# A change to a kernel

A Trainium2 kernel in raw Bass. Each change is traced through the code before it is run; then its result is given, and at the end why.

## The inputs

From the reference program:

~~~python
D_MODEL = 1024
BATCH = 1
SEQ = 256
DEPTH = 2
MIX_WIDTH = D_MODEL
N_MIXERS = 4
GROUP_WIDTH = MIX_WIDTH // N_MIXERS
N_GROUP_HEADS = 4
HEAD_DIM = GROUP_WIDTH // N_GROUP_HEADS
SHORT_CONV_WIDTH = 3
CHUNK = 128
IDX_HEADS = 4
IDX_DIM = 64
TOPK_MAX = 256
CONF_CONV_WIDTH = 31
Q_BLOCK = 128
ROPE_THETA = 10000.0
FFN_HIDDEN = -(-8 * D_MODEL // (3 * 256)) * 256
NORM_EPS = 1e-6
LN_EPS = 1e-5
NEG = -1e30
SPLIT_SIZES = (GROUP_WIDTH, GROUP_WIDTH, GROUP_WIDTH,
               GROUP_WIDTH, GROUP_WIDTH,
               GROUP_WIDTH, GROUP_WIDTH, GROUP_WIDTH,
               IDX_HEADS * IDX_DIM, IDX_DIM, IDX_HEADS,
               GROUP_WIDTH, GROUP_WIDTH)
IN_COLS = sum(SPLIT_SIZES)
DEPTH_2 = 1
GRID_W = 64
CTX_LEN = 256
D_MIX = D_MODEL
D_MLSTM = D_MIX // 2
MLSTM_HEADS = 4
MLSTM_DH = D_MLSTM // MLSTM_HEADS
QKV_BLOCK = 4
N_QKV_BLOCKS = D_MLSTM // QKV_BLOCK
CONV_K = 3
D_FOURIER = D_MIX - D_MLSTM
FOURIER_GROUPS = 4
D_IN_PROJ = 2 * D_MLSTM + D_FOURIER
def setup_inputs(seed=0):
    out = dict(first_inputs(seed))
    for name, value in second_inputs(seed + 1).items():
        if name != "x":
            out[name + "_2"] = value
    return out
def setup_inputs(seed=0):
    import zlib
    import numpy as np
    out = dict(_drawn_inputs(seed))
    spreads = {}
    factors = {'gmlp_ln_b': 3.81,
     'b_conf': 3.083,
     'g_post_ffn_2': 4.79,
     'mlstm_norm_w_2': 2.848,
     'b_router_group_2': 2.685,
     'b_router_expert_2': 5.661}
    for name, (base, spread) in spreads.items():
        noise = np.random.default_rng([zlib.crc32(name.encode()), seed]).standard_normal(out[name].shape)
        drawn = base * np.exp(spread * noise) if base else spread * noise
        out[name] = jnp.asarray(drawn.astype(out[name].dtype))
    for name, factor in factors.items():
        out[name] = (out[name] * factor).astype(out[name].dtype)
    return out
~~~

## The kernel

This version passes the check below. Parts that the changes do not touch are left out, as marked.

~~~python
from contextlib import ExitStack
import numpy as np
import concourse.bass as bass
from concourse import mybir
F32, F32R, I32 = mybir.dt.float32, mybir.dt.float32r, mybir.dt.int32
ALU = mybir.AluOpType
ACT = mybir.ActivationFunctionType
AX = mybir.AxisListType
P = 128
T = 256
NT = T // P
D = 1024
KD = D // P
# ... lines 14 to 29 left out
DH = MW // MH
NMOD = 6
ADA = 6
NE, EPG, NG = 16, 4, 4
DE = 512
QUAD = 4
# ... lines 36 to 53 left out
K_RANK = K_DFT + NT * 2 * T
K_SLOT = K_RANK + NE
K_BEFORE = K_SLOT + P
K_ONES = K_BEFORE + P
# ... lines 58 to 68 stand in the diff
N_SCRATCH = 13400
class Banks:
    def __init__(self):
        self.count, self.at = [0] * 8, {}
# ... lines 73 to 92 left out
def second_banks():
# ... lines 94 to 97 left out
    for s in range(4):
        b.add(s, f"gate{s}")
# ... lines 100 to 131 left out
    for n in range(4):
        b.add(4 + n, f"t2{n}")
# ... lines 134 to 150 left out
class Results:
# ... lines 152 to 161 left out
    def ready(self, eng, name, i=0):
        bank, n = self.index(name, i)
        eng.wait_ge(self.filled[bank], n + 1)
    def moved(self, ins, name):
        ins.then_inc(self.drained[self.plan.at[name][0]], 1)
# ... lines 167 to 171 left out
def f32(ap):
    return ap.bitcast(F32)
# ... lines 174 to 177 left out
        self.eng, self.sem, self.base, self.n = eng, sem, base, 0
# ... lines 179 to 186 left out
def build(nc, a, out):
    ctx = ExitStack()
    with ctx:
# ... lines 190 to 195 left out
        def sem(name):
            return ctx.enter_context(nc.semaphore(name))
# ... lines 198 to 201 left out
        const = sb("const", [P, N_CONST])
# ... lines 203 to 276 left out
        w_l = rounded_place("w_l", "m", 0, 4, 4096)
# ... lines 278 to 298 left out
        modc = again.take(4, KD, 2)
# ... lines 300 to 306 left out
        t1, t2, t3, t4 = (again.take(NT) for _ in range(4))
# ... lines 308 to 321 left out
        w_h = rounded_place("w_h", "blocks_w", 0, 3, 4096)
        xn_h, xn_l = rounded_place("xn_h", "hC", 0, NT, D), rounded_place("xn_l", "hT", 0, NT, D)
        choice = rounded_place("choice", "scratch", 0, 2, NT, 2 * P)
        choice_t = rounded_place("choice_t", "scratch", ft_at, QUAD, T)
        hidden = const[:, K_COS:K_COS + DE]
        aT2 = rounded_place("aT2", "const", K_COS + DE, 2, 4, P)
# ... lines 328 to 334 left out
        xm_h, z_h, u_h = rest_flat[:, 8192:12288], rest_flat[:, 0:4096], w_l[:, 0, :]
        h_rt = Region(scratch, N_SCRATCH, ctx_at).take(KD, T)
# ... lines 337 to 354 left out
        ada_l = [w_l[:, n, :] for n in range(4)] + [rest_flat[:, 8192:12288], rest_flat[:, 4096:8192]]
# ... lines 356 to 381 left out
        w2_hi, w2_lo, w2_first, h2_rounded, h2_ready = (sem("w2_hi"), sem("w2_lo"), sem("w2_first"), sem("h2_rounded"),
                                                        sem("h2_ready"))
# ... lines 384 to 396 stand in the diff
        xg_moved, xg_rounded, hidden_rounded = sem("xg_moved"), sem("xg_rounded"), sem("hidden_rounded")
        slot_ready, y_rounded, y_zero = sem("slot_ready"), sem("y_rounded"), sem("y_zero")
# ... lines 399 to 403 left out
        sec = Results(filled, drained, SEC, [DEPTH * n for n in LAY.count])
        B1, B0 = NFB // 2, (NFB + 1) // 2
        @block.sync
        def _(sp):
            for t in range(NT):
                sp.dma_start(x[:, t, :], a["x"][t * P:(t + 1) * P, :]).then_inc(x_in, 16)
            sp.dma_start(const[:, :], a["const"]).then_inc(const_in, 16)
            with sp.Fori(0, DEPTH) as l:
                res = layer_results(l)
                def w_in(name):
                    return a["w_in"][bass.ds(l, 1), :, IN_AT[name]:IN_AT[name] + KD * IN_COLS[name]]\
# ... lines 415 to 484 left out
            def load(src, c, q, after=True):
                if after:
                    i, kind = divmod(c - 4, 3)
                    sec.ready(sp, ("eG", "eU", "eD1")[kind], 2 * (QUAD * q + i))
# ... lines 489 to 512 left out
        def _(pe):
# ... lines 514 to 526 left out
            with pe.Fori(0, DEPTH) as l:
                res = layer_results(l)
                def to(job):
                    return bank[LAY.at[job][0]]
# ... lines 531 to 654 left out
                def out_proj(ks, first, last):
                    for n in range(4):
# ... lines 657 to 660 left out
                        for k in ks:
                            tok, o = slice(t * P, (t + 1) * P), (k % 4) * D + c * 512
                            pairs.append(((y_h[:, k, tok], y_l[:, k, tok]),
                                          (w_l[:, 2 + k // 4, o:o + 512], w_l[:, k // 4, o:o + 512])))
# ... lines 665 to 741 left out
            def to(job):
                return bank[SEC.at[job][0]]
# ... lines 744 to 759 left out
            for n, row in enumerate((0, 1, 3, 4)):
                for k in range(KD):
                    ins = pe.transpose(to("modT")[:, 2 * (KD * n + k):2 * (KD * n + k) + 2],
                                       modrow[:, row * D + k * P:row * D + (k + 1) * P], ident[0:2, 0:2])
            sec.done(ins, "modT")
            def gate(q):
                pe.wait_ge(gate_rows, q + 1)
                for n in (2 * q, 2 * q + 1):
                    o = (2 + 3 * q) * D + (n % 2) * 512
                    sec.room(pe, f"gate{n}")
                    sec.done(pe.matmul(bank[n][:, :], ident[0:2, 0:1].to_broadcast([2, P]), modrow[:, o:o + 512],
                                       start=True, stop=True), f"gate{n}")
            def transposes2(name, ready, rows):
                for t in range(NT):
                    pe.wait_ge(xn_ready, ready + t)
                    for n in range(4):
# ... lines 776 to 779 left out
                            ins = pe.transpose(to(f"{name}{n}")[:, k * T + t * P:k * T + (t + 1) * P],
                                               rows[:, t, c:c + P], ident)
                        if t == NT - 1:
# ... lines 783 to 790 stand in the diff
            wh, wl = columns(0, xm_h)
            pe.wait_ge(w2_first, 2)
            pe.wait_ge(w2_lo, 2)
            for q, (hh, hl) in enumerate(((hc_h, h_l), (h1_h, hl_l))):
                for j in range(MH):
                    at = slice(j * P, (j + 1) * P)
# ... lines 797 to 808 left out
            for q in range(2):
                sec.room(pe, f"z{q}")
                for g in range(2):
                    at = slice((2 * q + g) * P, (2 * q + g + 1) * P)
# ... lines 813 to 839 left out
            for t in range(NT):
                tok = slice(t * P, (t + 1) * P)
# ... lines 842 to 929 left out
            transposes2("t2", XN + 5, xn2)
            for n in range(4):
                sec.arrived(pe, f"t2{n}")
            pe.wait_ge(router_in, 32)
            for t in range(NT):
                sec.room(pe, f"rt{t}")
                sec.done(chain(to(f"rt{t}")[:, 0:NG + NE], [(h_rt[:, k, t * P:(t + 1) * P], w_rt[:, k, :]) for k in range(KD)]),
# ... lines 937 to 939 left out
            before, ones = const[:, K_BEFORE:K_BEFORE + P], const[:, K_ONES:K_ONES + P]
# ... lines 941 to 943 left out
            def gather(bank_, side, c):
                for kk in range(2):
                    k = 2 * c + kk
                    pairs = [(xn_p[:, t, k * P:(k + 1) * P], choice[:, side, t, :]) for t in range(NT) for xn_p in (xn_h, xn_l)]
# ... lines 948 to 950 left out
            def transposed_choice(bank_, side, n, i):
                for t in range(NT):
                    ins = pe.matmul(bank_[:, t * (P + 2):(t + 1) * (P + 2)], choice[:, side, t, n * P:(n + 1) * P],
# ... lines 954 to 966 left out
            def expert_pass(q, i, final=False):
                p, side = QUAD * q + i, i // 2
                more = not (final and i >= 2)
                for kind, name in enumerate(("eG", "eU")):
                    pe.wait_ge(lo_ready, 12 * p + 4 * kind + 4)
                    if kind == 0 and i % 2 == 0:
                        pe.wait_ge(xg_ready, 4 * (2 * q + side) + 4)
                    sec.room(pe, name, 2 * p)
                    o = (3 * i + kind) % 4
                    wh, wl = (v.rearrange("p (k n) -> p k n", k=KD) for v in (w_h[:, kind, :], w_l[:, o, :]))
                    xs = [xg[:, side, part, :, (i % 2) * P:(i % 2 + 1) * P] for part in range(2)]
                    sec.done(split_chain(to(name)[:, :], [((xs[0][:, k, :], xs[1][:, k, :]), (wh[:, k, :], wl[:, k, :]))
                                                          for k in range(KD)]), name)
                if more:
                    if i % 2 == 0:
                        pe.wait_ge(choice_ready, 2 * q + side + 2)
                    sec.room(pe, "e7", 10 * q + PIECES[i][0])
                    sec.done(gather(to("e7"), 1 - side, 2 * (i % 2)), "e7")
# ... lines 985 to 996 left out
                if more:
                    sec.room(pe, "e7", 10 * q + PIECES[i][1])
                    sec.done(gather(to("e7"), 1 - side, 2 * (i % 2) + 1), "e7")
                pe.wait_ge(lo_ready, 12 * p + 12)
                sec.arrived(pe, "e6", 6 * q + HIDDEN_T[i])
                o = (3 * i + 2) % 4
                for c, name in enumerate(("eD0", "eD1")):
                    sec.room(pe, name, 2 * p)
                    pairs = []
                    for j in range(4):
                        at = slice(j * D + c * 512, j * D + (c + 1) * 512)
                        pairs.append(((aT2[:, 0, j, :], aT2[:, 1, j, :]), (w_h[:, 2, at], w_l[:, o, at])))
                    sec.done(split_chain(to(name)[:, :], pairs), name)
                if more and i % 2:
                    for n, (name, at) in enumerate((("e6", 6 * q + CHOSEN_T6[i]), ("e7", 10 * q + CHOSEN_T7[i]))):
                        sec.room(pe, name, at)
                        sec.done(transposed_choice(to(name), 1 - side, n, (i + 1 + n) % QUAD), name)
            pe.wait_ge(choice_ready, 1)
# ... lines 1015 to 1025 stand in the diff
            pe.wait_ge(table_ready, 1)
            with pe.If(pe.value_load(table_i[0:1, OVER:OVER + 1], min_val=0, max_val=OVER) > 0):
                for i in range(QUAD):
# ... lines 1029 to 1033 left out
        def _(act):
            act.wait_ge(x_in, 16 * NT)
            with act.Fori(0, DEPTH) as l:
                res = layer_results(l)
                def to(job):
                    return bank[LAY.at[job][0]]
                def copy(job, dst, src, func=ACT.Copy, last=True):
                    ins = act.activation(dst, src, func)
                    if last:
                        res.moved(ins, job)
# ... lines 1044 to 1047 left out
                def rounded_first(dst, src):
                    for n in range(4):
                        at = slice(n * 1024, (n + 1) * 1024)
                        act.activation(dst[:, at], src[:, at], ACT.Copy).then_inc(w1_hi, 1)
                def rounded_in(dst, src, subs):
                    for n in subs:
                        at = slice(n * 1024, (n + 1) * 1024)
                        act.activation(dst[:, at], src[:, at], ACT.Copy).then_inc(in_hi, 1)
# ... lines 1056 to 1058 left out
                for n in range(4):
                    t, b = n // 2, n % 2
                    part = (slice(None), slice(4 * b, 4 * b + 4), slice(t * P, (t + 1) * P))
# ... lines 1062 to 1088 left out
                rounded_in(w_l[:, 2, :], m[:, 3, :], range(4))
# ... lines 1090 to 1099 left out
                for s in range(2):
                    act.wait_ge(m_in[s], 32 * l + 32)
                    rounded_in(w_l[:, 2 + s, :], m[:, s, :], range(4))
# ... lines 1103 to 1118 left out
                res.moved(ins, "cnT")
# ... lines 1120 to 1125 left out
                def rounded(slot, r, subs):
# ... lines 1127 to 1130 left out
                    for n in subs:
                        at = slice(n * SUB, (n + 1) * SUB)
                        act.activation(fw_h[:, 1 - slot, at], blocks_w[:, slot, at], ACT.Copy).then_inc(ffn_hi, 1)
                for job, dst in (("pT0", pT0), ("pT1a", pT1[:, 0]), ("pT1b", pT1[:, 1])):
                    res.ready(act, job)
                    copy(job, dst, to(job)[:, :].rearrange("p (h q) -> p h q", h=H))
# ... lines 1137 to 1142 left out
                for n in range(4):
                    t, b = n // 2, n % 2
                    res.arrived(act, f"tx2_{t}{b}")
                    part = (slice(None), slice(4 * b, 4 * b + 4), slice(t * P, (t + 1) * P))
# ... lines 1147 to 1158 left out
            def to(job):
                return bank[SEC.at[job][0]]
            def copy(job, dst, src):
                sec.ready(act, job)
                sec.moved(act.activation(dst, src, ACT.Copy), job)
            act.wait_ge(prm2_in, 16)
            act.activation(cs.rearrange("p k r -> p r k"), prm2[:, C2_C:C2_C + 2 * KD].rearrange("p (r k) -> p r k", r=2),
                           ACT.Silu).then_inc(silu_c, 1)
            def rounded_chunk(i, s):
                act.wait_ge(ada_in[s], 16 * before_ada[s] + 16 * i + 16)
                for j in range(4):
                    at = slice(j * 1024, (j + 1) * 1024)
# ... lines 1171 to 1188 left out
            def rounded_columns(s, high):
                act.wait_ge(m_in[s], (M01, M01, M23)[s] + 16)
                for j in range(4):
                    at = slice(j * 1024, (j + 1) * 1024)
                    act.activation(high[:, at], m[:, s, at], ACT.Copy).then_inc(w2_hi, 1)
            sec.ready(act, "ada4", 1)
            rounded_columns(0, xm_h)
            def gate(q):
# ... lines 1197 to 1207 stand in the diff
                        ins = act.activation(dst[:, f, :], to(f"{name}{n}")[:, k * T:(k + 1) * T], ACT.Identity,
                                             scale=modc[:, kind + 1, f, row:row + 1], bias=modc[:, kind, f, row:row + 1])
                    sec.moved(ins, f"{name}{n}")
                    if high is not None and n:
                        if n == 1:
                            sec.ready(act, f"{name}3")
                        rounded_rows(n - 1)
                if high is not None:
# ... lines 1216 to 1222 stand in the diff
            act.wait_ge(zeros_ready, 1)
            for j in range(MH):
                copy(f"xm{j}", xmp[:, j, :, 1:1 + CTX], to(f"xm{j}")[:, :].rearrange("p (s t) -> p s t", s=2))
            for q in range(2):
                sec.ready(act, f"z{q}")
                sec.moved(act.activation(szT[:, 2 * q:2 * q + 2, :], to(f"z{q}")[:, :].rearrange("p (g t) -> p g t", g=2),
# ... lines 1229 to 1239 left out
            sec.moved(act.activation(gf[0:ROWS, :], to("gates")[64:64 + ROWS, :], ACT.Copy), "gates")
# ... lines 1241 to 1254 left out
            sec.moved(act.activation(emn, to("rT")[:, 4 * ROWS:6 * ROWS].rearrange("p (t r) -> p t r", t=NT), ACT.Exp,
# ... lines 1256 to 1258 left out
            for h in range(MH):
# ... lines 1260 to 1266 left out
                sec.moved(ins, f"rb{h}")
            for p in range(2):
# ... lines 1269 to 1273 left out
                sec.moved(ins, f"hT{p}")
# ... lines 1275 to 1277 left out
                    act.activation(xn2[:, n // 2, (n % 2) * 512:(n % 2 + 1) * 512], bank[n][:, :], ACT.Square,
                                   accum_out=ss[:, n:n + 1]).then_inc(ss_ready, 1)
            result_squares("wo")
# ... lines 1281 to 1287 stand in the diff
                    at = slice(j * 1024, (j + 1) * 1024)
                    act.activation(w_h[:, c % 3, at], m[:, c % 4, at], ACT.Copy).then_inc(hi_ready, 1)
            for c in range(2):
                rounded(0, c)
            act.wait_ge(g_diff, 1)
            act.activation(ge, gd, ACT.Exp).then_inc(g_exp, 1)
            act.wait_ge(e_diff, 1)
            act.activation(t3, t3, ACT.Exp).then_inc(e_exp, 1)
            def gathered(name, side, c, n, at):
                sec.ready(act, name, at)
                for kk in range(2):
                    k = 2 * c + kk
                    ins = act.activation(xg_full[:, side, 1, k, :], to(name)[:, kk * T:(kk + 1) * T], ACT.Identity,
                                         scale=modc[:, 3, k, 0:1], bias=modc[:, 2, k, 0:1])
                    if kk == 0:
                        ins.then_inc(xg_moved, 1)
                sec.moved(ins, name)
            def rounded_tokens(name, side, c, n, at):
                act.wait_ge(xg_moved, n + 1)
                sec.arrived(act, name, at)
                act.activation(xg[:, side, 0, 2 * c:2 * c + 2, :], xg_full[:, side, 1, 2 * c:2 * c + 2, :], ACT.Copy)\
                    .then_inc(xg_rounded, 1)
            def choices(name, i, n):
                act.wait_ge(slot_ready, n + 1)
                sec.moved(act.activation(choice_t[:, i, :].rearrange("p (t q) -> p t q", t=NT),
                                         to(name)[:, 0:2 * (P + 4)].rearrange("p (t c) -> p t c", t=NT)[:, :, 0:P], ACT.Copy),
                          name)
            def expert_pass(q, i, final=False):
                p, side = QUAD * q + i, i // 2
# ... lines 1317 to 1319 left out
                sec.moved(act.activation(hidden, to("eG")[:, :], ACT.Silu), "eG")
# ... lines 1321 to 1323 left out
                for c in range(2):
                    tokens = "e7", 1 - side, 2 * (i % 2) + c, 2 * p + 4 + c, 10 * q + PIECES[i][c]
# ... lines 1326 to 1360 left out
        def _(dve):
            dve.memset(half[:, :], -0.5).then_inc(half_ready, 1)
            dve.wait_ge(const_in, 16)
            with dve.Fori(0, DEPTH) as l:
                res = layer_results(l)
                S = Steps(dve, dve_step, l * DVE_STEPS)
                def to(job):
                    return bank[LAY.at[job][0]]
# ... lines 1369 to 1374 left out
                def gained_piece(name, gain, dst, n):
# ... lines 1376 to 1379 left out
                    res.moved(dve.tensor_tensor(dst[:, 4 * b:4 * b + 4, t * P:(t + 1) * P],
                                                to(job)[:, :].rearrange("p (k q) -> p k q", k=4), g, ALU.mult), job)
                def rest_first(n0, s, high):
                    for n in (2, 3):
                        at = slice(n * 1024, (n + 1) * 1024)
                        dve.wait_ge(w1_hi, 12 * l + n0 + n + 1)
                        dve.tensor_tensor(w_l[:, s, at], m[:, s, at], f32(high[:, at]), ALU.subtract).then_inc(w1_lo, 1)
                def rest_of_h1(n):
                    t, b = n // 2, n % 2
                    part = (slice(None), slice(4 * b, 4 * b + 4), slice(t * P, (t + 1) * P))
                    dve.wait_ge(h1_rounded, 4 * l + n + 1)
                    dve.tensor_tensor(h1_l[part], hT[part], f32(h1_h[part]), ALU.subtract).then_inc(h1_ready, 1)
# ... lines 1392 to 1399 left out
                def rest_in(n0, slot_of, h_of, subs):
                    for i, n in enumerate(subs):
                        at = slice(n * 1024, (n + 1) * 1024)
                        dve.wait_ge(in_hi, IN_SUBS * l + n0 + i + 1)
                        dve.tensor_tensor(slot_of[0][:, at], slot_of[1][:, at], f32(h_of[:, at]), ALU.subtract).then_inc(in_lo, 1)
# ... lines 1405 to 1407 left out
                res.moved(dve.tensor_tensor(cpad[:, :, LONG - 1:], to("da")[:, :].rearrange("p (g t) -> p g t", g=2), sig,
# ... lines 1409 to 1459 left out
                for r in range(TOPK // 8):
# ... lines 1461 to 1479 left out
                    if r == 6:
                        dve.wait_ge(norm_rstd, 2 * l + 1)
                        for t in range(NT):
                            dve.tensor_scalar(zg[:, t, G:2 * G], zg[:, t, G:2 * G], bnag[:, t, 0:1], rstd[:, 2 + t:3 + t],
                                              ALU.subtract, ALU.mult).then_inc(v_norm, 1)
                    S.need(n)
                    settle(dve, passed)
                for t in range(NT):
                    dve.tensor_scalar(sel[t], work[t], TAKEN, 1.0, ALU.is_equal, ALU.subtract).then_inc(sel_ready, 1)
# ... lines 1489 to 1518 left out
                def rest_of_mix(g, n):
                    dve.wait_ge(mix_rounded, 4 * l + n)
                    part = (slice(None), slice(2 * g, 2 * g + 2), slice(None))
                    dve.tensor_tensor(y_l[part], yT[part], f32(y_h[part]), ALU.subtract).then_inc(mix_ready, 1)
# ... lines 1523 to 1567 left out
                def rest_of_h(n):
# ... lines 1569 to 1571 left out
                    dve.tensor_tensor(h_l[part], h_full[part], f32(h_h[part]), ALU.subtract).then_inc(h_ready, 1)
# ... lines 1573 to 1578 left out
                def ffn_hidden(j, i):
                    dve.wait_ge(silu_ready, 2 * NFB * l + 2 * i + j + 1)
                    dve.tensor_tensor(sga[:, j, :], sga[:, j, :], to(f"gu{j}")[:, T:2 * T], ALU.mult).then_inc(a_step, 1)
                    dve.wait_ge(a_step, 4 * (NFB * l + i) + 2 * j + 1)
                    dve.tensor_copy(a2[:, 0, j, :], sga[:, j, :]).then_inc(a_step, 1)
                    dve.wait_ge(a_step, 4 * (NFB * l + i) + 2 * j + 2)
# ... lines 1585 to 1596 left out
            def to(job):
                return bank[SEC.at[job][0]]
# ... lines 1599 to 1601 left out
            def normed(count, src, dst, o):
                for t in range(NT):
                    dve.wait_ge(rstd_ready, 4 * DEPTH + count + t + 1)
                    dve.tensor_scalar(dst[:, t, :], src[:, t, :], rstd[:, o + t:o + t + 1], None, ALU.mult).then_inc(xn_ready, 1)
            dve.wait_ge(silu_c, 1)
            dve.tensor_copy(cs2[:, 0], cs).then_inc(cs_ready, 1)
            dve.wait_ge(cs_ready, 1)
            dve.tensor_tensor(cs2[:, 1], cs, f32(cs2[:, 0]), ALU.subtract).then_inc(cs_ready, 1)
            def rest_of_chunk(i, s):
                for j in range(1, 4):
                    at = slice(j * 1024, (j + 1) * 1024)
                    dve.wait_ge(ada_hi, 4 * (ADA * i + s) + j + 1)
                    dve.tensor_tensor(ada_l[s][:, at], ada_w[s][:, at], f32(ada_h[s % 2][:, at]), ALU.subtract).then_inc(ada_lo, 1)
# ... lines 1615 to 1634 left out
            for q in range(2):
                part = modrow[:, (2 + 3 * q) * D:(3 + 3 * q) * D]
                dve.tensor_tensor(part, part, gpost[q], ALU.mult).then_inc(gate_rows, 1)
            copy("modT", modc.rearrange("p n k r -> p (n k r)"), to("modT")[:, 0:64])
            sec.arrived(dve, "modT")
            for kind, gain in ((1, C2_PREMIX), (3, C2_PREFFN)):
                S.then(dve.tensor_scalar(modc[:, kind], modc[:, kind], 1.0, None, ALU.add))
                ins = dve.tensor_tensor(modc[:, kind], modc[:, kind],
                                        prm2[:, gain:gain + KD].unsqueeze(2).to_broadcast([P, KD, 2]), ALU.mult)
                if kind == 1:
                    S.then(ins)
            ins.then_inc(mod_ready, 1)
# ... lines 1647 to 1649 left out
            def rest_of_columns(s, high, subs=range(4)):
                for j in subs:
                    at = slice(j * 1024, (j + 1) * 1024)
                    dve.wait_ge(w2_hi, 4 * s + j + 1)
                    dve.tensor_tensor(w_l[:, s, at], m[:, s, at], f32(high[:, at]), ALU.subtract).then_inc(w2_lo, 1)
            def rest_of_rows(q, dst, src, high):
                for n in range(4):
                    part = (slice(None), slice(2 * n, 2 * n + 2), slice(None))
                    dve.wait_ge(h2_rounded, 4 * q + n + 1)
                    dve.tensor_tensor(dst[part], src[part], f32(high[part]), ALU.subtract).then_inc(h2_ready, 1)
# ... lines 1660 to 1687 left out
            S.then(dve.scalar_tensor_tensor(gf[0:ROWS, :], gf[0:ROWS, :], 0.0, gx[0:ROWS, :], ALU.min, ALU.subtract))
            def scan(dst, src, op, start):
                S.did(dve.tensor_tensor_scan(dst[0:MH, :], src[0:MH, :], src[0:MH, :], start, op, ALU.bypass))
                b = slice(32, 32 + MH)
                S.then(dve.tensor_tensor_scan(dst[b, CTX - 1::-1], src[b, CTX - 1::-1], src[b, CTX - 1::-1], start, op, ALU.bypass))
                S.then(dve.tensor_tensor_scan(dst[b, S2 - 1:CTX - 1:-1], src[b, S2 - 1:CTX - 1:-1], src[b, S2 - 1:CTX - 1:-1],
                                              dst[b, 0:1], op, ALU.bypass))
            dve.wait_ge(zeros_ready, 3)
            scan(cum, gf, ALU.add, 0.0)
            S.then(dve.tensor_tensor(rr[0:ROWS, :], gi[0:ROWS, :], cum[0:ROWS, :], ALU.subtract))
            scan(rmax, rr, ALU.max, TAKEN)
            dve.tensor_tensor(cum[0:ROWS, CTX:S2], cum[0:ROWS, CTX:S2], rmax[0:ROWS, CTX:S2], ALU.add).then_inc(scan_ready, 1)
            def weigh(h):
                dve.wait_ge(e_masked, 4 * h + 4)
                for d in range(2):
                    for n, job in enumerate((f"qk{h}a", f"qk{h}b")):
# ... lines 1704 to 1708 left out
                        if d == 1:
                            sec.moved(ins, job)
                        elif n == 1:
                            ins.then_inc(s_ready, 1)
            def combine(h):
                for d in range(2):
# ... lines 1715 to 1720 left out
                    for t in range(NT):
                        dst = h_rows[:, t, h * DH:(h + 1) * DH]
                        if d == 0:
                            ins = dve.tensor_scalar(dst, o[:, t, 0:DH], rq2[:, t:t + 1], None, ALU.mult)
                        else:
                            ins = dve.scalar_tensor_tensor(dst, o[:, t, 0:DH], rq2[:, t:t + 1], dst, ALU.mult, ALU.add)
                    sec.moved(ins, job)
# ... lines 1728 to 1740 left out
            for n in range(8):
                t, h = n // MH, n % MH
                part = h_rows[:, t, h * DH:(h + 1) * DH]
                ins = dve.tensor_scalar(part, part, bag[:, n, 0:1], rstd[:, n:n + 1], ALU.subtract, ALU.mult)
# ... lines 1745 to 1750 left out
            def gated_add(name, count, q, done):
                halves = [slice(c * 512, (c + 1) * 512) for c in range(2)]
                for t in range(NT):
                    dve.wait_ge(rstd_ready, 4 * DEPTH + count + t + 1)
                    for c in range(2):
                        n = 2 * t + c
                        sec.moved(dve.scalar_tensor_tensor(tmp[:, n, :], bank[n][:, :], rstd[:, t:t + 1], gb[:, q, halves[c]],
# ... lines 1758 to 1764 left out
            def rest_of_piece(q, c, subs=range(4)):
                for j in subs:
                    at = slice(j * 1024, (j + 1) * 1024)
                    dve.wait_ge(hi_ready, 48 * q + 4 * c + j + 1)
                    dve.tensor_tensor(w_l[:, c % 4, at], m[:, c % 4, at], f32(w_h[:, c % 3, at]), ALU.subtract).then_inc(lo_ready, 1)
            gated_add("wo", 6, 0, x_ready)
            normed(8, x, xn2, 0)
            for t in range(NT):
# ... lines 1773 to 1778 stand in the diff
            dve.wait_ge(router_in, 32)
            for t in range(NT):
                sec.ready(dve, f"rt{t}")
                ins = dve.tensor_tensor(logit[:, t, :], to(f"rt{t}")[:, 0:NG + NE], b_rt, ALU.add)
                sec.moved(ins, f"rt{t}")
# ... lines 1784 to 1787 left out
            def first_max(dst, best, src, n):
                rank = const[:, K_RANK + NE - n:K_RANK + NE].unsqueeze(1).to_broadcast([P, NT, n])
                S.then(dve.tensor_reduce(best, src, AX.X, ALU.max))
                S.then(dve.tensor_tensor(dst, src, over(best, n), ALU.is_equal))
                S.then(dve.tensor_tensor(dst, dst, rank, ALU.mult))
                S.then(dve.tensor_reduce(t4, dst, AX.X, ALU.max))
                S.then(dve.tensor_tensor(dst, dst, over(t4, n), ALU.is_equal))
            first_max(gsel, t1, logit[:, :, 0:NG], NG)
            dve.tensor_tensor(gd, logit[:, :, 0:NG], over(t1, NG), ALU.subtract).then_inc(g_diff, 1)
# ... lines 1797 to 1802 left out
            S.then(dve.tensor_scalar(gsel, gsel, 1.0, -NEG, ALU.subtract, ALU.mult))
# ... lines 1804 to 1809 left out
            first_max(p2, t2, el, NE)
            dve.tensor_tensor(chosen, p1, p2, ALU.add).then_inc(chosen_ready, 1)
            dve.tensor_tensor(t3, t2, t1, ALU.subtract).then_inc(e_diff, 1)
            dve.wait_ge(g_exp, 1)
            dve.wait_ge(e_diff, 1)
            S.then(dve.tensor_reduce(t1, ge, AX.X, ALU.add))
            S.then(dve.reciprocal(t1, t1))
            dve.wait_ge(e_exp, 1)
            S.then(dve.tensor_scalar(t2, t3, 1.0, None, ALU.add))
            S.then(dve.reciprocal(t2, t2))
            S.then(dve.tensor_tensor(t1, t1, t2, ALU.mult))
            S.then(dve.tensor_tensor(t2, t3, t1, ALU.mult))
            dve.wait_ge(chosen_ready, 1)
            S.then(dve.tensor_tensor(p1, p1, over(t1, NE), ALU.mult))
            S.then(dve.tensor_tensor(p2, p2, over(t2, NE), ALU.mult))
            S.then(dve.tensor_tensor(comb[:, :, 0:NE], p1, p2, ALU.add))
            sec.ready(dve, "rank")
            S.then(dve.scalar_tensor_tensor(place[:, :, 0:NE], to("rank")[:, 0:2 * NE].rearrange("p (t e) -> p t e", t=NT), 1.0,
                                            chosen, ALU.add, ALU.mult))
# ... lines 1829 to 1844 stand in the diff
            def rest_of_tokens(side, c, n):
                dve.wait_ge(xg_rounded, n + 1)
                at = slice(2 * c, 2 * c + 2)
                dve.tensor_tensor(xg[:, side, 1, at, :], xg_full[:, side, 1, at, :], f32(xg[:, side, 0, at, :]),
                                  ALU.subtract).then_inc(xg_ready, 1)
            def expert_pass(q, i, final=False):
                p, side = QUAD * q + i, i // 2
                more = not (final and i >= 2)
                rest_of_piece(q, 3 * i + 2)
                if i % 2 and not final:
                    choose(p + 3, (i + 3) % QUAD, side)
                ahead = not (final and i == QUAD - 1)
                def ahead_of(c, *subs):
                    if ahead:
                        rest_of_piece(q, 3 * i + c, subs)
                def tokens(c):
                    if more:
                        rest_of_tokens(1 - side, 2 * (i % 2) + c, 2 * p + 4 + c)
# ... lines 1863 to 1865 left out
                sec.moved(dve.tensor_tensor(hidden, hidden, to("eU")[:, :], ALU.mult), "eU")
                ahead_of(3, 1, 2)
                dve.wait_ge(hidden_rounded, p + 1)
                sec.moved(dve.tensor_tensor(aT2[:, 1].rearrange("p j s -> p (j s)"), to("e6")[:, :],
                                            f32(aT2[:, 0].rearrange("p j s -> p (j s)")), ALU.subtract), "e6")
# ... lines 1871 to 1876 left out
                for c, name in enumerate(("eD0", "eD1")):
# ... lines 1878 to 1881 left out
                                slot_weights(bank_, at, (i + 1 + n) % QUAD, p + 1 + n)
                        ahead_of(4, 3)
                    dve.wait_ge(y_rounded, 2 * p + c + 1)
# ... lines 1885 to 1893 stand in the diff
                S.then(dve.scalar_tensor_tensor(over_1, over_n, n + 1.0, over_e, ALU.is_equal, ALU.mult))
                which = over_1.unsqueeze(1).to_broadcast([P, NT, NE])
# ... lines 1896 to 1899 left out
                S.then(dve.tensor_tensor(over_1, over_1, const[:, K_RANK:K_RANK + NE], ALU.mult))
# ... lines 1901 to 1907 left out
            choose(2, 2, 1)
            for n in range(2, OVER):
                overflow(n)
            S.then(dve.tensor_scalar(table[:, 0:OVER], table[:, 0:OVER], 1.0, -1.0, ALU.max, ALU.mult))
            S.did(dve.tensor_scalar(table[:, 0:OVER], table[:, 0:OVER], float(NE), None, ALU.add))
            S.then(dve.tensor_copy(table[:, OVER:OVER + 1], over_n[:, NE - 1:NE]))
            dve.tensor_copy(table_i[:, :], table).then_inc(table_ready, 1)
            split_weights(slice(NE, NPASS))
            with dve.Fori(0, NE // QUAD) as q:
                for i in range(QUAD):
                    expert_pass(q, i)
            with dve.If(dve.value_load(table_i[0:1, OVER:OVER + 1], min_val=0, max_val=OVER) > 0):
                for i in range(QUAD):
# ... lines 1921 to 1923 left out
        def _(pool):
# ... lines 1925 to 1929 left out
            def root(S, dst, src, n, scale, eps, ready):
                v = ms[:, dst:dst + n]
# ... lines 1932 to 1936 left out
                pool.tensor_tensor(rstd[:, dst:dst + n], v, half[:, 0:n], ALU.pow).then_inc(ready, 1)
# ... lines 1938 to 1941 left out
            with pool.Fori(0, DEPTH) as l:
                res = layer_results(l)
                S = Steps(pool, pool_step, l * POOL_STEPS)
                def rest_of(hi, count, dst, src, high, subs, done):
                    for i, n in enumerate(subs):
                        at = slice(n * 1024, (n + 1) * 1024)
                        pool.wait_ge(hi, count + i + 1)
                        settle(pool, passed)
                        pool.tensor_tensor(dst[:, at], src[:, at], f32(high[:, at]), ALU.subtract).then_inc(done, 1)
                row_roots(S, 4 * l)
                rest_of(w1_hi, 12 * l, w_l[:, 2, :], m[:, 2, :], dadg_h, range(2), w1_pool)
                rest_of(w1_hi, 12 * l + 4, w_l[:, 0, :], m[:, 0, :], vqi_h, range(2), w1_pool)
# ... lines 1954 to 1957 left out
                rest_of(w1_hi, 12 * l + 8, w_l[:, 1, :], m[:, 1, :], dadg_h, range(2), w1_pool)
# ... lines 1959 to 1977 left out
                rest_of(in_hi, IN_SUBS * l + 10, w_l[:, 0, :], m[:, 0, :], w_l[:, 2, :], range(2), out_lo)
                pool.wait_ge(var_ready, 2 * l + 1)
                root(S, 2, bnag[:, 0:2, 1], 2, None, LN_EPS, norm_rstd)
                rest_of(in_hi, IN_SUBS * l + 14, w_l[:, 1, :], m[:, 1, :], w_l[:, 3, :], (0,), out_lo)
# ... lines 1982 to 1994 left out
                rest_of(in_hi, IN_SUBS * l + 15, w_l[:, 1, :], m[:, 1, :], w_l[:, 3, :], (1, 2, 3), out_lo)
# ... lines 1996 to 1999 left out
            def rest_of_chunk(i, s):
                pool.wait_ge(ada_hi, 4 * (ADA * i + s) + 1)
                settle(pool, passed)
                pool.tensor_tensor(ada_l[s][:, 0:1024], ada_w[s][:, 0:1024], f32(ada_h[s % 2][:, 0:1024]), ALU.subtract)\
# ... lines 2004 to 2010 left out
            for j in range(2):
                at = slice(j * 1024, (j + 1) * 1024)
                pool.wait_ge(w2_hi, j + 1)
                pool.tensor_tensor(w_l[:, 0, at], m[:, 0, at], f32(xm_h[:, at]), ALU.subtract).then_inc(w2_first, 1)
# ... lines 2015 to 2042 left out
            row_roots(S, N + 10)
            sec.ready(pool, "wo3")
            pool.tensor_scalar(y2[:, 0, :], half[:, 0:1].to_broadcast([P, D]), 0.0, None, ALU.mult).then_inc(y_zero, 1)
# ... lines 2046 to 2051 stand in the diff
    c[:, K_ID:K_ID + P] = np.eye(P)
    angle = np.arange(T, dtype=np.float32)[:, None] * (np.float32(ROPE_THETA) ** (-np.arange(0, HD, 2, dtype=np.float32) / HD))
    angle = angle.astype(np.float32).astype(np.float64).reshape(NT, P, HD // 2).transpose(1, 0, 2)
# ... lines 2055 to 2063 left out
    c[:, K_RANK:K_SLOT] = np.arange(NE, 0, -1)
    c[:, K_SLOT:K_BEFORE] = np.arange(1, P + 1)
# ... lines 2066 to 2081 left out
def layouts(i):
# ... lines 2083 to 2087 left out
    a["w_in"] = np.concatenate([by_partition(np.concatenate(groups[n], 2)) for n in IN_COLS], 2)
# ... lines 2089 to 2125 left out
    a["const"], a["pos"] = constants()
    return {f"in_{k}": np.ascontiguousarray(v) for k, v in a.items()}
def kernel(**inputs):
# ... lines 2129 to 2132 left out
    args = {n[3:]: nc.dram_tensor(n, v.shape, F32, kind="ExternalInput").ap() for n, v in arrays.items()}
    out = nc.dram_tensor("out", (T, D), F32, kind="ExternalOutput").ap()
    build(nc, args, out)
    return run_bass_kernel_spmd(nc, [arrays], core_ids=[0]).results[0]["out"].reshape(1, T, D)
~~~

## The check

Each version is built for the chip and then run in the instruction-level simulator with its race detector on. The run must end, and the outputs must be finite and agree with the reference within bounds. A version can fail by a data race, a semaphore race, a deadlock, NaN or inf, wrong values, a read of memory that it has not written, or a refusal by the build. The simulator fills memory that was never written with NaN and refuses most reads of bytes that still belong to an earlier tile.

## Change 1, to the kernel above

~~~diff
--- before.py
+++ after.py
@@ -58,11 +58,9 @@
 N_CONST = K_ONES + P
 IN_COLS = {"vqi": 512, "kwi": 68, "dadg": 512, "qk": 512, "guv": 512, "abac": 512, "ah": 256}
 IN_AT = dict(zip(IN_COLS, np.cumsum([0] + [KD * w for w in IN_COLS.values()])[:-1].tolist()))
-N_IN = KD * sum(IN_COLS.values())
 BLOCK = 3 * KD * FB
 GU = 2 * KD * FB
 SUBS, SUB = 6, BLOCK // 6
-EXPERT = 3 * 4096
 TAPS_FIRST = 18
 IN_SUBS = 18
 DVE_STEPS, POOL_STEPS = 123, 14
@@ -384,13 +382,13 @@
         rows_in, pos_in, ctx_in, heads_in, router_in = (sem("rows_in"), sem("pos_in"), sem("ctx_in"), sem("heads_in"),
                                                      sem("router_in"))
         ada_hi, ada_lo, ada_first, cs_ready = sem("ada_hi"), sem("ada_lo"), sem("ada_first"), sem("cs_ready")
-        a_step, silu_c, mod_ready, mod_rows, gate_rows = sem("a_step"), sem("silu_c"), sem("mod_ready"), sem("mod_rows"), sem("gate_rows")
+        a_step, silu_c, mod_ready, gate_rows = sem("a_step"), sem("silu_c"), sem("mod_ready"), sem("gate_rows")
         x_ready, zeros_ready, pre_ready, act_ready = sem("x_ready"), sem("zeros_ready"), sem("pre_ready"), sem("act_ready")
         f_abs, f_log, scan_ready, e_masked, s_ready = (sem("f_abs"), sem("f_log"), sem("scan_ready"), sem("e_masked"),
                                                        sem("s_ready"))
         h_var, h_rstd, hn_ready, y_ready = sem("h_var"), sem("h_rstd"), sem("hn_ready"), sem("y_ready")
-        g_diff, g_exp, e_diff, e_exp, comb_ready = (sem("g_diff"), sem("g_exp"), sem("e_diff"), sem("e_exp"),
-                                                    sem("comb_ready"))
+        g_diff, g_exp, e_diff, e_exp, first_weights = (sem("g_diff"), sem("g_exp"), sem("e_diff"), sem("e_exp"),
+                                                       sem("first_weights"))
         piece_in = [sem(f"piece{n}_in") for n in range(4)]
         chosen_ready, choice_ready, table_ready = sem("chosen_ready"), sem("choice_ready"), sem("table_ready")
         hi_ready, lo_ready, xg_ready = sem("hi_ready"), sem("lo_ready"), sem("xg_ready")
@@ -783,8 +781,8 @@
                             sec.done(ins, f"{name}{n}")
             XN = 4 * DEPTH
             gate(0)
+            gate(1)
             transposes2("tc", XN + 1, ctx_x)
-            gate(1)
             transposes2("tl", XN + 3, xn2)
             def columns(s, high):
                 return (w.rearrange("p (k n) -> p k n", k=KD) for w in (high, w_l[:, s, :]))
@@ -1015,11 +1013,13 @@
             for c in range(4):
                 sec.room(pe, f"first{c}")
                 sec.done(gather(to(f"first{c}"), 0, c), f"first{c}")
+            pe.wait_ge(first_weights, 1)
             for n in range(2):
                 sec.room(pe, f"first_sT{n}")
                 sec.done(transposed_choice(to(f"first_sT{n}"), 0, n, n), f"first_sT{n}")
             pe.wait_ge(y_zero, 3)
             scatter(QUAD - 1, first=True)
+            pe.wait_ge(lo_ready, 8)
             with pe.Fori(0, NE // QUAD) as q:
                 for i in range(QUAD):
                     expert_pass(q, i)
@@ -1197,11 +1197,12 @@
                 for n in (2 * q, 2 * q + 1):
                     copy(f"gate{n}", gb[:, q, (n % 2) * 512:(n % 2 + 1) * 512], to(f"gate{n}")[:, :])
             gate(0)
-            def modulated(name, dst, kind, row, high=None):
+            gate(1)
+            def modulated(name, dst, kind, row, high=None, pieces=range(4)):
                 def rounded_rows(n):
                     sec.arrived(act, f"{name}{n}")
                     act.activation(high[:, 2 * n:2 * n + 2, :], dst[:, 2 * n:2 * n + 2, :], ACT.Copy).then_inc(h2_rounded, 1)
-                for n in range(4):
+                for n in pieces:
                     sec.ready(act, f"{name}{n}")
                     for k in range(2):
                         f = 2 * n + k
@@ -1216,7 +1217,6 @@
                     rounded_rows(3)
             act.wait_ge(mod_ready, 1)
             modulated("tc", hC, 0, 1, hc_h)
-            gate(1)
             modulated("tl", hT, 0, 0, h1_h)
             sec.ready(act, "ada5", 1)
             rounded_columns(1, z_h)
@@ -1281,7 +1281,7 @@
             for t in range(NT):
                 act.wait_ge(x_ready, 2 + t + 1)
                 act.activation(xn2[:, t, :], x[:, t, :], ACT.Square, accum_out=ss[:, t:t + 1]).then_inc(ss_ready, 1)
-            modulated("t2", h_rt, 2, 0)
+            modulated("t2", h_rt, 2, 0, pieces=(0, 1))
             def rounded(q, c, subs=range(4)):
                 act.wait_ge(piece_in[c % 4], 16 * (3 * q + c // 4) + 16)
                 for j in subs:
@@ -1773,6 +1773,13 @@
                 dve.wait_ge(xn_ready, 4 * DEPTH + 4 + t + 1)
                 S.then(dve.tensor_copy(xn_h[:, t, :], xn2[:, t, :]))
                 S.did(dve.tensor_tensor(xn_l[:, t, :], xn2[:, t, :], f32(xn_h[:, t, :]), ALU.subtract))
+                if t == 0:
+                    for n in (2, 3):
+                        sec.ready(dve, f"t2{n}")
+                        for f in (2 * n, 2 * n + 1):
+                            ins = dve.tensor_scalar(h_rt[:, f, :], to(f"t2{n}")[:, f % 2 * T:(f % 2 + 1) * T],
+                                                    modc[:, 3, f, 0:1], modc[:, 2, f, 0:1], ALU.mult, ALU.add)
+                        sec.moved(ins, f"t2{n}")
             for i in range(QUAD):
                 S.did(dve.tensor_copy(pick_w[:, i, 2:2 + P], ident))
             rest_of_piece(0, 0)
@@ -1829,16 +1836,22 @@
             def split_weights(e):
                 S.then(dve.tensor_copy(comb_h[:, :, e], comb[:, :, e]))
                 S.then(dve.tensor_tensor(comb_l[:, :, e], comb[:, :, e], f32(comb_h[:, :, e]), ALU.subtract))
-            split_weights(slice(0, NE))
-            def choose(e, i, side):
+            def slots(e, side):
                 for n in range(2):
                     for t in range(NT):
-                        dve.tensor_scalar(choice[:, side, t, n * P:(n + 1) * P], const[:, K_SLOT:K_SLOT + P],
+                        ins = dve.tensor_scalar(choice[:, side, t, n * P:(n + 1) * P], const[:, K_SLOT:K_SLOT + P],
                                                 place[:, t, bass.ds(e + n, 1)], None, ALU.is_equal)
+                return ins
+            def weights(e, i):
+                for n in range(2):
+                    for t in range(NT):
                         for part, src in enumerate((f32(comb_h[:, :, :]), comb_l)):
                             at = P + 2 - t * (P + 2) + part
                             ins = dve.tensor_copy(pick_w[:, i + n, at:at + 1], src[:, t, bass.ds(e + n, 1)])
-                ins.then_inc(choice_ready, 1)
+                return ins
+            def choose(e, i, side):
+                slots(e, side)
+                weights(e, i).then_inc(choice_ready, 1)
             def slot_weights(name, at, i, n):
                 sec.ready(dve, name, at)
                 dve.tensor_reduce(slot_w[:, i:i + 1], to(name)[:, P:P + 4], AX.X, ALU.add).then_inc(slot_ready, 1)
@@ -1885,9 +1898,10 @@
                     at = slice(c * 512, (c + 1) * 512)
                     sec.moved(dve.scalar_tensor_tensor(y2[:, 1, at], to(name)[:, :], slot_w[:, i:i + 1], f32(y2[:, 0, at]),
                                                        ALU.mult, ALU.subtract), name)
-            choose(0, 0, 0)
+            slots(0, 0).then_inc(choice_ready, 1)
+            split_weights(slice(0, NE))
+            weights(0, 0).then_inc(first_weights, 1)
             sec.moved(dve.tensor_scalar(over_e, to("rank")[:, 2 * NE:3 * NE], P + 0.5, None, ALU.is_gt), "rank")
-            rest_of_piece(0, 1)
             sec.arrived(dve, "rank")
             S.then(dve.tensor_tensor_scan(over_n, over_e, over_e, 0.0, ALU.add, ALU.bypass))
             def overflow(n):
@@ -2046,6 +2060,10 @@
             pool.tensor_scalar(y2[:, 1, :], half[:, 0:1].to_broadcast([P, D]), 0.0, None, ALU.mult).then_inc(y_zero, 1)
             pool.tensor_scalar(choice_t[:, QUAD - 1, :], half[:, 0:1].to_broadcast([P, T]), 0.0, None, ALU.mult)\
                 .then_inc(y_zero, 1)
+            for j in range(4):
+                at = slice(j * 1024, (j + 1) * 1024)
+                pool.wait_ge(hi_ready, 4 + j + 1)
+                pool.tensor_tensor(w_l[:, 1, at], m[:, 1, at], f32(w_h[:, 1, at]), ALU.subtract).then_inc(lo_ready, 1)
             result_root(12)
 def constants():
     c = np.zeros((P, N_CONST), np.float64)
~~~

### Trace

1. Hunks in order.
- Constants: `N_IN` and `EXPERT` are removed.
- Semaphores: `mod_rows` and `comb_ready` go; `first_weights` is new.
- PE: `gate(1)` moves ahead of `transposes2("tc", ...)`; banks 2 and 3, `gate_rows`.
- PE: `wait_ge(first_weights, 1)` before `first_sT`, and `wait_ge(lo_ready, 8)` before the expert loop.
- ScalarE: `gate(1)` moves ahead of `tc`; `modulated` gains `pieces`, and `t2` is done for pieces 0 and 1 only.
- VectorE: takes `t22` and `t23`, writing `h_rt[:, 4:8]`.
- VectorE: `choose` is split into `slots` and `weights`.
- VectorE: the first choice is reordered around `split_weights`, and `rest_of_piece(0, 1)` is removed.
- GpSimd: four subtracts into `w_l[:, 1]`, each incrementing `lo_ready`.

2. Removed names: does a printed line still use one? No printed line uses `N_IN`, `EXPERT`, `mod_rows` or `comb_ready`. Uses in omitted lines cannot be seen.

3. `gate(1)`, PE side. It waits `gate_rows >= 2`. VectorE increments that in `for q in range(2)`, before its `copy("modT", ...)`. PE has already issued the `modT` transposes, so VectorE needs nothing later from PE there. The plan adds `gate2` and `gate3` to banks 2 and 3 through `b.add(s, f"gate{s}")`. ScalarE copies both gates before waiting for `mod_ready`, and VectorE reaches `mod_ready` without a gate copy in the printed lines. No cycle appears.

4. `t2` split. `b.add(4 + n, f"t2{n}")` puts pieces 2 and 3 in banks 6 and 7, while ScalarE reads banks 4 and 5, so there is no bank conflict. Could VectorE block PE? `transposes2("t2", XN + 5, xn2)` needs `xn_ready` from `normed(8, x, xn2, 0)`, which VectorE issues before this loop for both token tiles. So `sec.ready(dve, "t22")` waits only for work already enabled.
The operands are one PSUM tensor and two `[P, 1]` fp32 scalars with an SBUF output, which is legal for VectorE. The arithmetic is `x * modc[3] + modc[2]`, equal to the former `scale` and `bias` with kind 2, row 0.
The `modc` bytes were written by VectorE itself. Is that write complete? ScalarE waited for `mod_ready`, produced `hC`, PE consumed it, and VectorE's `sec.ready` follows PE, so it is ordered.
PE waits `sec.arrived(pe, f"t2{n}")` for all four before reading `h_rt`. Each `moved` is on the second of two VectorE instructions, and the Trainium skill gives that queue as strict FIFO. This closes.

5. `slots` and `weights`. The old `choose` gave one `choice_ready` increment; now `slots(0, 0).then_inc(choice_ready, 1)` gives the first and `choose(2, 2, 1)` the second. PE's in-loop wait is `2 * q + side + 2`: 2 at q=0, side 0, unchanged. `place` is finished by an `S.then` before `slots`.
`weights(0, 0)` reads `comb_h` and `comb_l` after `split_weights(slice(0, NE))`, whose two writes are both `S.then`. Its columns are 130 and 131 for t=0, and 0 and 1 for t=1, beside the identity in 2:130. PE waits for `first_weights` before `transposed_choice`. The gathers before that read `choice`, not `pick_w`. This closes.

6. Pool's new subtract. `pool.wait_ge(hi_ready, 4 + j + 1)` waits 5, 6, 7, 8, the four increments of ScalarE's `rounded(0, 1)`. `m[:, 1]` is loaded by then because ScalarE waited for `piece_in[1]`. The old readers of `w_l[:, 1]` include `out_proj`; Pool has passed `sec.ready(pool, "wo3")`, so the write is free to start. All operands are SBUF.

7. `lo_ready` formerly had one incrementer among the printed lines, VectorE, in piece order 0, 1, 2, and so on. The wait `lo_ready >= 12 * p + 4 * kind + 4` then named a piece exactly: 4 meant piece 0, 8 meant piece 1, 12 meant piece 2. Now piece 0 (4) and piece 2 (4) come from VectorE and piece 1 (4) from Pool. Can the count 8 be reached without piece 1?

8. VectorE by hand. `rest_of_piece(0, 0)` adds 4. After the first choice and the overflow work it enters `expert_pass(0, 0)`, whose first action is `rest_of_piece(q, 3 * i + 2)`, piece 2. That waits `hi_ready` 9, 10, 11, 12, and adds 4. Neither VectorE nor ScalarE waits on Pool's piece 1 in a printed line: `y_zero` is incremented by Pool before those subtracts, and `hi_ready` is ScalarE's alone. ScalarE reaching 12 shows that piece 2 is rounded, not that Pool has subtracted piece 1. With Pool held after `y_zero`, the count is 4 + 4 + 0 = 8, and `pe.wait_ge(lo_ready, 8)` passes.

9. Does something make piece 2 wait until PE has passed that wait? Only ScalarE's rounding of piece 2 could. The lines of ScalarE's `expert_pass` between `p, side = ...` and the `hidden` activation are left out, and so are the lines that prepare the first pass. If `rounded(q, 3 * i + 2)` stood behind `sec.ready(act, "eG", ...)`, piece 2 would follow PE's first matmuls and 8 would be exact.
The printed lines give no need for that. Piece 2 uses `w_h[:, 2]` and `m[:, 2]`, not the slots that `eG` and `eU` of pass 0 read, and VectorE asks for it as the first action of the pass. Rounding it at the start of the pass is the natural place. The guard is thus not shown, and probably absent.

10. Consequence. PE's in-pass waits of 4 and 8 add nothing once 8 has been counted. For `eU` it reads `w_l[:, 1]` while Pool may still be writing it. The loader's `sec.ready(sp, "eU", ...)` for c=5 then lets `m[:, 1]` be refilled while Pool may still read it. The Trainium skill says engines synchronize only through semaphores, so Pool's likely early finish is timing and not an order. The root is one wait that two different sets of increments can satisfy.

11. Elsewhere the code keeps Pool's share on its own semaphore: `w1_pool` beside `w1_lo`, and `w2_first` beside `w2_lo`. PE waits on both `w2_first` and `w2_lo`. Here the two shares meet in one count. At 12 all three pieces are in, and later counts are VectorE's alone, so only the waits up to 8 are ambiguous.

12. Weighing. The gate move, the `t2` split and the choice split close. The fault met first is `pe.wait_ge(lo_ready, 8)`, which Pool's four increments or VectorE's four for piece 2 can complete. A data race on `w_l[:, 1]` follows from it, but the ambiguous wait comes earlier. The reservation is the unseen place of ScalarE's piece-2 rounding. The forecast is a semaphore race.

Verdict before the run: it fails with a semaphore race (chance of passing: 30 in 100).

### Result

The version failed with a semaphore race.

~~~text
SemaphoreRace: DVE (I-6632) increments semaphore 218:lo_ready from 8 to 9 and is not ordered after PE (I-2957)'s wait for it >= 8, which can be met by Pool (I-7666) (incremented it to 5), Pool (I-7668) (incremented it to 6), Pool (I-7670) (incremented it to 7), Pool (I-7672) (incremented it to 8) and also by Pool (I-7666) (incremented it to 5), Pool (I-7668) (incremented it to 6), Pool (I-7670) (incremented it to 7) and this update: on hardware the wait may pass after either.
~~~

## Trying a fix

Step 8 found this: the message's PE wait for `lo_ready` >= 8 counts Pool's piece 1, yet DVE's unordered piece-2 increment, 8 to 9, can replace Pool's last. DVE must count Pool's share before its loop; that keeps all later counts.

~~~diff
--- before.py
+++ after.py
@@ -1928,4 +1928,5 @@
             dve.tensor_copy(table_i[:, :], table).then_inc(table_ready, 1)
             split_weights(slice(NE, NPASS))
+            dve.wait_ge(lo_ready, 8)
             with dve.Fori(0, NE // QUAD) as q:
                 for i in range(QUAD):
~~~

DVE's piece 2 now follows all eight increments of pieces 0 and 1, so only those can meet PE's wait, and later counts stay exact. Pool needs `wo3` and ScalarE's `hi_ready` up to 8, both enabled before DVE's new wait, so no deadlock is expected. The count total is unchanged. What remains is an omitted wait on `lo_ready` or a second fault in the moved `t2` or choice work; both look unlikely. Chance of passing: 85 in 100.

The patched version passed the check.

The run confirms that 8 now means pieces 0 and 1; on a chip the patched version was not run. It cures the fault and gives up only the overlap of VectorE's piece 2 with Pool's piece 1. "DVE must count Pool's share" is too strong: a semaphore of Pool's own, waited for by PE, would do, with the counts that PE waits for on `lo_ready` lowered by Pool's four. No hunk was tested alone. No second place shows in the printed code.

## Why change 1 failed

The rule that decides the case: an increment that a wait did not count, and that is large enough to replace one that it counted, is safe only when it is ordered after the wait, or after the increments that the wait counted. It comes from how the check treats a wait for at least a count.

Before the change `rest_of_piece(0, 1)` stood on VectorE, so one engine gave the counts in piece order.

A chip could be harmed (not run): PE may read `w_l[:, 1]` for `eU` while Pool still writes its last quarter.

The trace in hindsight. Step 8 decided it. Its sum 4 + 4 + 0 is a more extreme order than the one in the message, with the same cause.

For the failing version step 11 is wrong in "At 12 all three pieces are in" and "only the waits up to 8 are ambiguous". `ahead_of(3, 0)` adds the first increment of piece 3 with no wait for PE's `eD0`, so 4 + 3 + 4 + 1 = 12 can come with a Pool quarter outstanding (likely, not run). In the patched version 12 does name all three pieces.

Step 9 rested on ScalarE's left-out lines. The result settles that doubt: VectorE's first piece-2 increment is not ordered after PE's wait. The data race on `w_l[:, 1]` that steps 10 and 12 derive is closed by the same added wait.

To carry over. When part of a counted job moves to another engine but keeps the same semaphore, check whether the first engine's later increments can fill the count before the moved ones land; the consumer's wait on that same semaphore does not stop that by itself.
